# A change to a kernel

A Trainium2 kernel in raw Bass. Each change is traced through the code before it is run; then its result is given, and at the end why.

## The inputs

From the reference program:

~~~python
D_MODEL = 1024
BATCH = 1
SEQ = 128
DEPTH = 1
DEC_BATCH = 1
DEC_SEQ = 256
PAST_LEN = 128
GRID_W = 64
N_HEADS = 16
QK_NOPE_DIM = 64
QK_ROPE_DIM = 32
V_DIM = 64
Q_LORA = 384
KV_LORA = 256
ROPE_BASE = 10000.0
Q_BLOCK = 128
ATTN_SCALE = 1.0 / math.sqrt(QK_NOPE_DIM + QK_ROPE_DIM)
CONV_C = D_MODEL
CONV_K = 31
CONV_PAD = CONV_K // 2
N_EXPERTS = 64
TOP_K = 8
N_GROUPS = 8
TOPK_GROUPS = 4
EXPERT_FF = 256
ROUTED_SCALE = 2.5
EPS = 1e-6
N_MOD = 6
IN_COLS = Q_LORA + KV_LORA + QK_ROPE_DIM + 2 * CONV_C + 2 * D_MODEL
SPLITS = [Q_LORA, Q_LORA + KV_LORA, Q_LORA + KV_LORA + QK_ROPE_DIM,
          Q_LORA + KV_LORA + QK_ROPE_DIM + 2 * CONV_C]
kernel_name = "hybrid_mla_conformer_moe_dit_step"
_drawn_inputs = setup_inputs
def setup_inputs(seed: int = 0) -> dict:
    key = jax.random.key(seed)
    ks = iter(jax.random.split(key, 40))
    def nrm(shape, scale=1.0):
        return jax.random.normal(next(ks), shape, jnp.float32) * scale
    def gain(shape):
        return 1.0 + 0.05 * jax.random.normal(next(ks), shape, jnp.float32)
    L, D = DEPTH, D_MODEL
    return {
        'x_prompt': nrm((BATCH, SEQ, D)),
        'x_sample': nrm((DEC_BATCH, DEC_SEQ, D)),
        'cache_ckv': nrm((DEC_BATCH, L, PAST_LEN, KV_LORA)),
        'cache_krope': nrm((DEC_BATCH, L, PAST_LEN, QK_ROPE_DIM)),
        'c': nrm((DEC_BATCH, D)),
        'c_ctx': nrm((D,)),
        'mod_w': nrm((L, D, N_MOD * D), 0.5 * D ** -0.5),
        'mod_b': nrm((L, N_MOD * D), 0.02),
        'norm1_g': gain((L, D)),
        'w_in': nrm((L, D, IN_COLS), D ** -0.5),
        'q_norm_g': gain((L, Q_LORA)),
        'w_uq': nrm((L, Q_LORA, N_HEADS * (QK_NOPE_DIM + QK_ROPE_DIM)), Q_LORA ** -0.5),
        'kv_norm_g': gain((L, KV_LORA)),
        'w_ukv': nrm((L, KV_LORA, N_HEADS * (QK_NOPE_DIM + V_DIM)), KV_LORA ** -0.5),
        'w_o_attn': nrm((L, N_HEADS * V_DIM, D), (N_HEADS * V_DIM) ** -0.5),
        'conv_w': nrm((L, CONV_K, CONV_C), CONV_K ** -0.5),
        'conv_b': nrm((L, CONV_C), 0.02),
        'conv_ln_g': gain((L, CONV_C)),
        'conv_ln_b': nrm((L, CONV_C), 0.02),
        'w_pw2': nrm((L, CONV_C, D), CONV_C ** -0.5),
        'w_out': nrm((L, D, D), D ** -0.5),
        'norm2_g': gain((L, D)),
        'router_w': nrm((L, D, N_EXPERTS), D ** -0.5),
        'router_bias': nrm((L, N_EXPERTS), 0.01),
        'exp_w_gate': nrm((L, N_EXPERTS, D, EXPERT_FF), D ** -0.5),
        'exp_w_up': nrm((L, N_EXPERTS, D, EXPERT_FF), D ** -0.5),
        'exp_w_down': nrm((L, N_EXPERTS, EXPERT_FF, D), EXPERT_FF ** -0.5),
        'sh_w_gate': nrm((L, D, EXPERT_FF), D ** -0.5),
        'sh_w_up': nrm((L, D, EXPERT_FF), D ** -0.5),
        'sh_w_down': nrm((L, EXPERT_FF, D), EXPERT_FF ** -0.5),
        'final_g': gain((D,)),
    }
def setup_inputs(seed=0):
    import zlib
    import numpy as np
    out = dict(_drawn_inputs(seed))
    spreads = {}
    factors = {'cache_ckv': 3.012,
     'cache_krope': 4.772,
     'q_norm_g': 8.0,
     'conv_b': 4.098,
     'conv_ln_g': 2.872,
     'conv_ln_b': 4.268}
    for name, (base, spread) in spreads.items():
        noise = np.random.default_rng([zlib.crc32(name.encode()), seed]).standard_normal(out[name].shape)
        drawn = base * np.exp(spread * noise) if base else spread * noise
        out[name] = __import__('jax').numpy.asarray(drawn.astype(out[name].dtype))
    for name, factor in factors.items():
        out[name] = (out[name] * factor).astype(out[name].dtype)
    return out
~~~

## The kernel

This version passes the check below. Parts that the changes do not touch are left out, as marked.

~~~python
from contextlib import ExitStack
import concourse.bass as bass
from concourse import mybir
F32 = mybir.dt.float32
F32R = mybir.dt.float32r
I32 = mybir.dt.int32
ALU = mybir.AluOpType
ACT = mybir.ActivationFunctionType
AX = mybir.AxisListType.X
P = 128
D = 1024
KD = D // P
NT = 3
# ... lines 14 to 16 left out
H, ND, VD = 16, 64, 64
HD = ND + RD
SCALE = float(HD) ** -0.5
LATW = QL + KVL + RD
CK = 31
PAD = CK // 2
CW = 400
ZW = CW + CK - 1
NE, FF, TOPK, NG = 64, 256, 8, 8
EPS = 1e-6
# ... lines 27 to 29 left out
IW = 2048
NRAW, NHL = 4, 3
UNROLL = 8
NO_TOKEN = 4096
def constants():
# ... lines 35 to 38 left out
    pick = np.zeros((P, 2))
    pick[[2, 3, 4], 0] = 1
    pick[[0, 1, 4], 1] = 1
# ... lines 42 to 50 left out
    at, n = {}, 0
    for k, v in parts.items():
        at[k] = (n, n + v.shape[1])
        n += v.shape[1]
    return np.concatenate([np.asarray(v, np.float32) for v in parts.values()], axis=1), at
def front_items():
    it = [("mod", b, h) for b in range(4) for h in range(2)]
    it += [("lat", b, h) for b in range(2) for h in range(2)]
# ... lines 59 to 61 left out
    it += [("uk",), ("uv",)]
    it += [("mod", b, h) for b in range(4, 12) for h in range(2)]
    it += [("wo", j) for j in range(4)]
    it += [("pw2", j) for j in range(4)]
    it += [("wout", b, h) for b in range(2) for h in range(2)]
# ... lines 67 to 75 stand in the diff
        if j == 1:
            g += [("qnT", c) for c in range(3)] + [("ckT", c) for c in range(2)]
    g += [("gl", j) for j in range(16)]
    g += [("uq", b, t) for b in range(3) for t in range(NT)]
    g += [("krT",)]
# ... lines 81 to 83 left out
    for h in range(H + 3):
# ... lines 85 to 88 left out
        if h < H and h % 2 == 0:
            g += [("mod", 4 + h // 2)]
# ... lines 91 to 108 left out
def hybrid_step(nc, x_prompt, x_sample, cache_ckv, cache_krope, c, c_ctx, mod_w, mod_b, norm1_g, w_in,
                q_norm_g, w_uq, kv_norm_g, w_ukv, w_o_attn, conv_w, conv_b, conv_ln_g, conv_ln_b, w_pw2,
                w_out, norm2_g, router_w, router_bias, exp_w_gate, exp_w_up, exp_w_down,
                sh_w_gate, sh_w_up, sh_w_down, final_g, consts, at,
                y_prompt, y_sample, new_ckv, new_krope):
    items = front_items()
    item_no = {n: i for i, n in enumerate(items)}
    NI = len(items)
# ... lines 117 to 119 left out
    with ExitStack() as ctx:
        base = 16512
        def sb(name, shape, off_kb, dt=F32):
            return nc.alloc_sbuf_tensor_at(name, shape, dt, offset=base + int(off_kb * 1024))
        def sem(name):
            return ctx.enter_context(nc.semaphore(name))
        def dram(name, shape):
# ... lines 127 to 132 stand in the diff
        CN = consts.shape[1]
        con = sb("con", [P, CN], A)
        vt = sb("vt", [P, 64], A + 3.625)
        cwt = sb("cwt", [P, KD * CK], A + 3.875)
        stat = sb("stat", [P, 64], A + 5)
# ... lines 138 to 146 left out
        x = sb("x", [P, NT, D], A + 8)
# ... lines 148 to 152 left out
        lat = sb("lat", [P, NT + 1, LATW], A + 65)
# ... lines 154 to 158 left out
        modr1 = sb("modr1", [5, 4 * 512], A + 109)
        xn = sb("xn", [P, NT, D], A + 97)
        junk = sb("junk", [P, D], A + 117)
        vrow = sb("vrow", [P, P], A + 121)
        cwrow = sb("cwrow", [CK, D], A + 121.5)
# ... lines 164 to 235 left out
        fgr = sb("fgr", [P, D], A + 105)
        tjunk = sb("tjunk", [P, 512], A + 109)
        tout = [sb(f"tout{i}", [P, D], A + 113 + 4 * i) for i in range(2)]
        sig_d = dram("sig_d", [16, P, T])
        h2_d = dram("h2_d", [T, D])
        x1_d = dram("x1_d", [P, NT, D])
        g2_d = dram("g2_d", [P, 2, D])
        y_d = dram("y_d", [T * TOPK, D])
        sh_d = dram("sh_d", [P, NT, D])
# ... lines 245 to 250 left out
        def cst_of(name, rows=P):
            a, b = at[name]
            return con[0:rows, a:b]
        ident, before, ones, iota = (cst_of(n) for n in ("ident", "before", "ones", "iota"))
        cosv = cst_of("cos").rearrange("p (t a f) -> p t a f", t=2, a=2)
        sinv = cst_of("sin").rearrange("p (t a f) -> p t a f", t=2, a=2)
# ... lines 257 to 266 stand in the diff
        seq = {"a": 0, "v": 0, "p": 0}
        vt_done, cst_done = sem("vt_done"), sem("cst_done")
        ssq_done, rms_v, rms_a, rstd_done, xn_done = (sem(n) for n in ("ssq_done", "rms_v", "rms_a", "rstd_done", "xn_done"))
        ab1_done, pos_done, var_step, pv_half = sem("ab1_done"), sem("pos_done"), sem("var_step"), sem("pv_half")
        f_done, fhi_done, flo_done = sem("f_done"), sem("fhi_done"), sem("flo_done")
# ... lines 272 to 280 left out
        mod_done = sem("mod_done")
# ... lines 282 to 316 left out
        def got(eng, g):
            b, n = use[g]
            eng.wait_ge(filled[b], n + 1)
            return psum[b]
# ... lines 321 to 343 left out
        halves = [n for n in items if n[0] in ("mod", "lat", "wout", "shgu") and n[-1] == 0]
        def wait_used(eng, i):
            n = items[i]
# ... lines 347 to 350 left out
            if kind in ("lat", "uq", "wout"):
                last = (kind, a, 2)
            elif kind in ("gate", "wo", "pw2"):
                last = ({"gate": "gl"}.get(kind, kind), 2 * a + 1)
            else:
                last = {"mod": ("mod", a), "conv": ("cg", a), "uk": ("uk", 7), "uv": ("uv", 3, 1),
                        "router": ("rt", 2), "shgu": ("shgu", 2), "shd": ("shd", 2, 1)}[kind]
            got(eng, last)
        def wait_pt_used(eng, h):
            if h % 2:
                got(eng, ("pv", h // 2))
# ... lines 362 to 369 stand in the diff
            return eng.value_load(rounds_i[0:1, 0:1], min_val=NE // UNROLL - 2, max_val=ROUNDS * NE // UNROLL - 2) + 1
        def in_order(eng, step):
            eng.wait_ge(rtab_done, 1)
            last = rounds_of(eng)
            for k in range(UNROLL):
# ... lines 375 to 385 left out
        def item_shape(n):
            return {"mod": (4, 512), "lat": (4, 336), "conv": (8, 256), "gate": (8, 256), "uq": (3, 512),
                    "uk": (2, 1024), "uv": (2, 1024), "wo": (8, 256), "pw2": (8, 256), "wout": (4, 512),
                    "router": (8, 64), "shgu": (4, 512), "shd": (2, 1024)}[n[0]]
        def cut(tile, n):
            k, w = item_shape(n)
            return tile[:, 0:k * w].rearrange("p (k n) -> p k n", k=k)
        def hl(n):
            i = (item_no[n] - NI) % NHL
            return cut(hi[i], n), cut(lo[i], n)
        def cond_of(t):
            return 0 if t == 0 else 1
# ... lines 398 to 412 stand in the diff
                    _, b, h = n
                    return mod_w[0, 512 * h:512 * h + 512, 512 * b:512 * b + 512]
                if kind == "lat":
                    _, b, h = n
                    return w_in[0, 512 * h:512 * h + 512, 336 * b:336 * b + 336]
                if kind == "gate":
                    return w_in[0, :, LATW + 2048 + 256 * n[1]:LATW + 2048 + 256 * n[1] + 256]
                if kind == "uq":
                    return w_uq[0, :, 512 * n[1]:512 * n[1] + 512]
                if kind in ("wo", "pw2"):
                    return {"wo": w_o_attn, "pw2": w_pw2}[kind][0, :, 256 * n[1]:256 * n[1] + 256]
                if kind == "wout":
                    _, b, h = n
                    return w_out[0, 512 * h:512 * h + 512, 512 * b:512 * b + 512]
# ... lines 427 to 468 stand in the diff
                    sp.wait_ge(sgs_out[1], 16 * 8)
                    sp.wait_ge(pv_out, KD)
                    sp.dma_start(siga[:, :, :], sig_d[0:8].rearrange("j p t -> p j t")).then_inc(siga_in, 16)
                    sp.dma_start(sigc[:, :, :], sig_d[8:16].rearrange("j p t -> p j t")).then_inc(sigc_in, 16)
                if items[i] == ("wout", 0, 1):
# ... lines 474 to 494 left out
            def load_down(i, k):
# ... lines 496 to 499 left out
                sp.dma_start(raw[s][:, :], sv).then_inc(xraw_in[s], 16)
# ... lines 501 to 505 left out
            sp.wait_ge(lo_done, NI - 2)
            load_gate_up(0, 0)
            sp.wait_ge(lo_done, NI - 1)
            load_down(0, 0)
            sp.wait_ge(lo_done, NI)
# ... lines 511 to 540 left out
            for t in range(NT):
                sp.wait_ge(y_done, t + 1)
                dst = y_prompt[0] if t == 0 else y_sample[0, (t - 1) * P:t * P, :]
                sp.dma_start(dst, tout[t % 2][:, :]).then_inc(y_out[t % 2], 16)
# ... lines 545 to 548 left out
        def _(pool):
            pool.memset(zb[:, :, :], 0.0).then_inc(zpad_done, 1)
            pool.wait_ge(latn_done, 2 * NT)
            pool.dma_start(new_ckv[0, 0], lat[:, 0, QL:QL + KVL]).then_inc(cks_out, 16)
            pool.dma_start(new_krope[0, 0], lat[:, 0, QL + KVL:LATW]).then_inc(cks_out, 16)
            pool.wait_ge(krT_done, 1)
            pool.tensor_copy(kT[ND:HD, 1:H, :], kT[ND:HD, 0:1, :].to_broadcast([RD, H - 1, 512])).then_inc(krep_done, 1)
            pool.wait_ge(xn_done, NT)
            pool.dma_start(modr2[4:5, :], mod_b[:, 2048:6144]).then_inc(biasrow2_in, 16)
# ... lines 558 to 594 left out
                gather(0, k)
            in_order(pool, step)
        @block.scalar
        def _(act):
            def split(i):
# ... lines 600 to 610 stand in the diff
            link(act, "a", act.activation(silc[:, :], vt[:, V_C:V_C + 16], ACT.Silu))
            for cc in range(2):
# ... lines 613 to 640 stand in the diff
            for b in range(2):
                split(item_no[("lat", b, 0)] + 2)
                split(item_no[("lat", b, 1)] + 2)
                for t in range(NT):
                    p = got(act, ("lat", b, t))
                    act.activation(lat[:, t, 336 * b:336 * b + 336], p[:, 0:336], ACT.Copy).then_inc(lat_done, 1)
            act.wait_ge(lat_done, 2 * NT)
            for t in range(NT):
                act.activation(junk[:, 0:QL], lat[:, t, 0:QL], ACT.Square, accum_out=stat[:, 16 + t:17 + t]).then_inc(ssq_done, 1)
                act.wait_ge(ssq_done, NT + 2 * t + 1)
                act.activation(junk[:, 0:KVL], lat[:, t, QL:QL + KVL], ACT.Square, accum_out=stat[:, 19 + t:20 + t]).then_inc(ssq_done, 1)
                act.wait_ge(ssq_done, NT + 2 * t + 2)
            act.wait_ge(rms_v, 2)
            act.activation(stat[:, 32:38], stat[:, 24:30], ACT.Sqrt).then_inc(rms_a, 1)
            for j in range(KD):
                split(item_no[("conv", j)] + 2)
# ... lines 657 to 660 left out
                if j == 1:
                    for k in range(3):
                        act.wait_ge(f_done, KD + k + 1)
                        act.activation(qnh[:, k, :], ftmp[:, k % 2, :], ACT.Copy).then_inc(fhi_done, 1)
                    for k in range(2):
                        p = got(act, ("ckT", k))
                        act.activation(ckh[:, k, :], p[:, :], ACT.Copy).then_inc(fhi_done, 1)
# ... lines 668 to 680 left out
            for b in range(3):
                split(item_no[("uq", b)] + 2)
                for t in range(NT):
                    p = got(act, ("uq", b, t))
                    act.activation(qtok[:, t, 512 * b:512 * b + 512], p[:, :], ACT.Copy).then_inc(qtok_done, 1)
# ... lines 686 to 691 left out
            act.activation(kT[ND:HD, 0, :], p[0:RD, :], ACT.Copy).then_inc(krT_done, 1)
            for i in range(8):
                p = got(act, ("uk", i))
                act.activation(kT[0:ND, 2 * i, :], p[0:ND, :], ACT.Copy).then_inc(kT_done, 1)
                act.activation(kT[0:ND, 2 * i + 1, :], p[ND:P, :], ACT.Copy).then_inc(kT_done, 1)
            for h in range(0, H, 2):
                p = got(act, ("qT", h))
                act.activation(qT[:, h, :], p[0:HD, 0:T], ACT.Copy).then_inc(qT_act, 1)
            split(item_no[("uv",)] + 2)
            for kt in range(4):
                for b in range(2):
                    p = got(act, ("uv", kt, b))
                    act.activation(V[:, kt, 512 * b:512 * b + 512], p[:, :], ACT.Copy).then_inc(v_done, 1)
            def exps(h):
                for t in range(NT):
# ... lines 707 to 711 left out
                    act.activation(pr[:, h % 3, a:a + w], p[:, 0:w], ACT.Exp, scale=SCALE,
                                   bias=mx[:, h % 2, t:t + 1],
                                   accum_out=mx[:, h % 2, 4 + t:5 + t]).then_inc(exp_done, 1)
            for h in range(H + 4):
                if h < H:
                    exps(h)
                if h >= 4 and h % 2 == 0:
                    i = (h - 4) // 2
                    p = got(act, ("pv", i))
                    act.activation(aT[:, i, :], p[:, 0:T], ACT.Copy).then_inc(pv_out, 1)
# ... lines 722 to 726 left out
                if 2 <= h < H + 2:
# ... lines 728 to 730 left out
                    act.activation(pT[:, 0:512], p[:, :], ACT.Copy).then_inc(pTv_done, 1)
                    p = got(act, ("pT", h - 2, 1))
                    act.activation(pT[:, 512:896], p[:, 0:384], ACT.Copy).then_inc(pTa_done, 1)
            act.wait_ge(pv_out, KD)
            for k in range(KD):
                act.activation(aTh[:, k, :], aT[:, k, :], ACT.Copy).then_inc(ahi_done, 1)
            split(item_no[("wo", 0)] + 2)
            for k in range(KD):
# ... lines 739 to 741 left out
                act.activation(sq[:, k % 2, :], conv_out(k), ACT.Square).then_inc(sq_done, 1)
            split(item_no[("wo", 1)] + 2)
            act.wait_ge(lnv_done, 1)
            act.activation(sq[:, 1, :], sq[:, 0, :], ACT.Sqrt).then_inc(lns_done, 1)
            for k in range(KD):
# ... lines 747 to 749 left out
                for a, b, o in ((0, P, 0), (P + PAD, P + PAD + 2 * P, P)):
                    act.activation(zf[:, k % 2, o:o + b - a], conv_out(k)[:, a:b], ACT.Silu,
                                   scale=vt[:, V_LG + k:V_LG + k + 1], bias=vt[:, V_LB + k:V_LB + k + 1]).then_inc(zf_done, 1)
                act.wait_ge(zf_done, 2 * k + 2)
                act.activation(swished(k), zf[:, k % 2, :], ACT.Copy).then_inc(znh_done, 1)
            for j in (2, 3):
                split(item_no[("wo", j)] + 2)
            for j in range(4):
                split(item_no[("pw2", j)] + 2)
                for k in (2 * j, 2 * j + 1):
                    act.wait_ge(m_done, KD + k + 1)
                    act.activation(mh[:, k, :], m[:, k, :], ACT.Copy).then_inc(mh_done, 1)
            def rows_of(v, dst):
                for cc in range(2):
                    for b in range(2):
                        p = got(act, ("bc", v, cc, b))
                        act.activation(dst[:, cc, 512 * b:512 * b + 512], p[:, :], ACT.Copy).then_inc(bc_a, 1)
# ... lines 767 to 771 left out
            for t in range(NT):
# ... lines 773 to 775 left out
                act.activation(junk2[:, :], x1[:, t, :], ACT.Square, accum_out=stat[:, 40 + t:41 + t]).then_inc(ssq2_done, 1)
                act.wait_ge(r2v, t + 1)
                act.activation(stat[:, 48 + t:49 + t], stat[:, 44 + t:45 + t], ACT.Sqrt).then_inc(r2a, 1)
            rows_of(5, g2)
            for k in range(KD):
                p = got(act, ("h2T", k))
                act.activation(h2h[:, k, :], p[:, 0:T], ACT.Copy).then_inc(h2h_done, 1)
# ... lines 783 to 788 left out
            for t in range(NT):
                p = got(act, ("shgu", t))
                act.activation(shs[:, t, :], p[:, 0:FF], ACT.Silu).then_inc(shs_done, 1)
            def gate_up_hi(i, k, q):
# ... lines 793 to 796 left out
                src = raw[s][:, :].rearrange("p (w k n) -> p k w n", w=2, k=4)
                dst = hi[s][:, :].rearrange("p (k w n) -> p k w n", w=2, k=4)
                act.activation(dst, src, ACT.Copy).then_inc(ghi_done, 1)
            def down_hi(i, k):
# ... lines 801 to 804 left out
                act.activation(hi[s][:, :], raw[s][:, :], ACT.Copy).then_inc(dhi_done, 1)
            def turn_hi(i, k):
# ... lines 807 to 810 left out
                for b in range(2):
                    act.activation(xgh[k % 2][:, 4 * b:4 * b + 4, :],
                                   psum[2 + b][:, :].rearrange("p (k n) -> p k n", k=4), ACT.Copy).then_inc(xgh_done, 1)
            def gate_act(i, k):
# ... lines 815 to 818 left out
                act.activation(sg[:, :], psum[k % 2][:, 0:FF], ACT.Silu).then_inc(sg_done, 1)
            def hidden_hi(i, k):
# ... lines 821 to 824 left out
                act.activation(hdh[k % 2][:, :], psum[4][:, 0:FF], ACT.Copy).then_inc(hdh_done, 1)
            def rows_out(i, k):
# ... lines 827 to 831 left out
                act.activation(ys[k % 2][:, 512:D], psum[7][:, :], ACT.Copy).then_inc(ys_done, 1)
# ... lines 833 to 850 left out
            for t in range(NT):
                p = got(act, ("shT", t))
                act.activation(shTh[:, t, :], p[:, 0:FF], ACT.Copy).then_inc(shTh_done, 1)
            act.wait_ge(x1_out, 16)
            act.wait_ge(h2_done, NT)
            for t in range(NT):
                for b in range(2):
                    p = got(act, ("shd", t, b))
                    act.activation(shy[:, t, 512 * b:512 * b + 512], p[:, :], ACT.Copy).then_inc(shy_done, 1)
# ... lines 860 to 863 left out
            for t in range(NT):
                for b in range(2):
# ... lines 866 to 869 left out
                    act.activation(tjunk[:, :], tsum[t % 2][:, 512 * b:512 * b + 512], ACT.Square,
                                   accum_out=stat[:, 16 + n:17 + n]).then_inc(tss_done, 1)
                act.wait_ge(trv, t + 1)
                act.activation(stat[:, 60 + t:61 + t], stat[:, 57 + t:58 + t], ACT.Sqrt).then_inc(tra, 1)
        @block.vector
        def _(dve):
            def split(i):
                if i >= NI:
                    return
# ... lines 879 to 885 stand in the diff
                dve.tensor_tensor(cst[:, :].rearrange("p (k r) -> p k r", r=4)[:, :, 2 * cc + 1],
                                  silc[:, 8 * cc:8 * cc + 8],
# ... lines 888 to 905 stand in the diff
            for cc in range(2):
                dve.scalar_tensor_tensor(out=abv[:, 0, cc, :], in0=pv[:, 1, cc, :], scalar=1.0,
                                         in1=vt[:, V_G1:V_G1 + 8], op0=ALU.add, op1=ALU.mult).then_inc(ab1_done, 1)
# ... lines 909 to 914 stand in the diff
                for cc, a, b in ((0, 0, TC), (1, TC, T)):
                    ins = dve.tensor_scalar(ftmp[:, k % 2, a:b], p[:, a:b], abv[:, 0, cc, k:k + 1],
                                            abv[:, 1, cc, k:k + 1], ALU.mult, ALU.add)
                ins.then_inc(f_done, 1)
                if k:
                    dve.wait_ge(fhi_done, k)
                    dve.tensor_tensor(hTl[:, k - 1, :], ftmp[:, (k - 1) % 2, :], hTh[:, k - 1, :].bitcast(F32),
                                      ALU.subtract).then_inc(flo_done, 1)
            dve.wait_ge(fhi_done, KD)
            dve.tensor_tensor(hTl[:, KD - 1, :], ftmp[:, (KD - 1) % 2, :], hTh[:, KD - 1, :].bitcast(F32),
                              ALU.subtract).then_inc(flo_done, 1)
            for b in range(2):
                split(item_no[("lat", b, 0)] + 2)
                split(item_no[("lat", b, 1)] + 2)
            dve.wait_ge(small_in, 64)
            dve.wait_ge(ssq_done, 3 * NT)
            link(dve, "v", dve.tensor_scalar(stat[:, 24:27], stat[:, 16:19], 1.0 / QL, EPS, ALU.mult, ALU.add))
            dve.tensor_scalar(stat[:, 27:30], stat[:, 19:22], 1.0 / KVL, EPS, ALU.mult, ALU.add).then_inc(rms_v, 1)
            dve.wait_ge(rms_a, 2)
            dve.reciprocal(stat[:, 32:38], stat[:, 32:38]).then_inc(rstd_done, 1)
            dve.wait_ge(rstd_done, 2)
            for t in range(NT):
                dve.tensor_scalar(lat[:, t, 0:QL], lat[:, t, 0:QL], stat[:, 32 + t:33 + t], None, ALU.mult).then_inc(latn_done, 1)
                dve.scalar_tensor_tensor(out=lat[:, t, QL:QL + KVL], in0=lat[:, t, QL:QL + KVL],
                                         scalar=stat[:, 35 + t:36 + t], in1=gkv[:, :],
                                         op0=ALU.mult, op1=ALU.mult).then_inc(latn_done, 1)
# ... lines 941 to 956 left out
            dve.tensor_copy(kr[:, 0:RD], lat[:, 0, QL + KVL:LATW]).then_inc(kr_done, 1)
            taps = [(2 * q + n % 2, n // 2) for q in range(KD // 2) for n in range(2 * CK)]
            tap_no = {}
            def conv_tap(j, k):
                src, dst = zb[:, j + 1, k:k + CW], conv_out(j)
                wk = cwt[:, CK * j + k:CK * j + k + 1]
                if k == 0:
                    dve.wait_ge(z_done, j + 1)
                    if j >= 2:
                        dve.wait_ge(conv_step, tap_no[j - 2, CK - 1])
                        dve.wait_ge(conv_step, tap_no[j - j % 2 - 1, CK - 1])
# ... lines 968 to 981 left out
            for j in range(KD):
# ... lines 983 to 990 left out
                if j == 1:
                    for k in range(3):
                        p = got(dve, ("qnT", k))
                        dve.wait_ge(flo_done, KD + k - 1)
                        dve.tensor_scalar(ftmp[:, k % 2, :], p[:, 0:T], vt[:, V_QG + k:V_QG + k + 1], None,
                                          ALU.mult).then_inc(f_done, 1)
                        dve.wait_ge(fhi_done, KD + k + 1)
                        dve.tensor_tensor(qnl[:, k, :], ftmp[:, k % 2, :], qnh[:, k, :].bitcast(F32),
                                          ALU.subtract).then_inc(flo_done, 1)
                    for k in range(2):
                        p = got(dve, ("ckT", k))
                        dve.wait_ge(fhi_done, KD + 3 + k + 1)
                        dve.tensor_tensor(ckl[:, k, :], p[:, :], ckh[:, k, :].bitcast(F32),
                                          ALU.subtract).then_inc(flo_done, 1)
# ... lines 1005 to 1022 left out
            dve.tensor_copy(stat[:, 52:53], stat[:, 12:13]).then_inc(qrope_done, 1)
# ... lines 1024 to 1030 left out
            for h in range(H + 1):
                if h < H:
                    for t in range(NT):
# ... lines 1034 to 1040 left out
                        dve.tensor_scalar(mx[:, h % 2, t:t + 1], mx[:, h % 2, 8 + t:9 + t], -SCALE, None,
                                          ALU.mult).then_inc(nmax_done, 1)
# ... lines 1043 to 1058 left out
            def gated(k):
                p = got(dve, ("wo", k))
                dve.tensor_tensor(m[:, k, :], p[:, 0:T], siga[:, k, :], ALU.mult).then_inc(m_done, 1)
            p = got(dve, ("mean",))
            dve.wait_ge(conv_step, KD * CK)
            for k in range(KD):
                dve.scalar_tensor_tensor(out=conv_out(k), in0=p[:, 0:CW], scalar=-1.0 / D, in1=conv_out(k),
                                         op0=ALU.mult, op1=ALU.add).then_inc(cen_done, 1)
# ... lines 1067 to 1073 left out
            dve.tensor_scalar(sq[:, 0, :], p[:, 0:CW], 1.0 / D, EPS, ALU.mult, ALU.add).then_inc(lnv_done, 1)
            dve.wait_ge(lns_done, 1)
            link(dve, "v", dve.reciprocal(lnr[:, :], sq[:, 1, :]))
            for k in range(KD):
                dve.tensor_tensor(conv_out(k), conv_out(k), lnr[:, :], ALU.mult).then_inc(zn_done, 1)
# ... lines 1079 to 1092 left out
            for j in range(4):
                split(item_no[("pw2", j)] + 2)
                for k in (2 * j, 2 * j + 1):
                    p = got(dve, ("pw2", k))
                    link(dve, "v", dve.tensor_tensor(mt[:, k % 2, :], p[:, 0:T], sigc[:, k, :], ALU.mult))
                    dve.tensor_tensor(m[:, k, :], m[:, k, :], mt[:, k % 2, :], ALU.add).then_inc(m_done, 1)
# ... lines 1099 to 1101 left out
            for cc in range(2):
                for b in range(2):
                    g = ("bc", 4, cc, b)
                    p = got(dve, g)
                    dve.scalar_tensor_tensor(out=a2[:, cc, 512 * b:512 * b + 512], in0=p[:, :], scalar=1.0,
                                             in1=g2row[:, 512 * b:512 * b + 512], op0=ALU.add,
                                             op1=ALU.mult).then_inc(bc_v, 1)
            def normed2(t):
                dve.wait_ge(ssq2_done, t + 1)
                dve.tensor_scalar(stat[:, 44 + t:45 + t], stat[:, 40 + t:41 + t], 1.0 / D, EPS, ALU.mult, ALU.add).then_inc(r2v, 1)
# ... lines 1112 to 1119 left out
                dve.tensor_tensor(v, v, b2[:, cc, :].rearrange("t (p c) -> t p c", c=KD), ALU.add).then_inc(h2_done, 1)
            dve.wait_ge(xr_in, 32)
            dve.wait_ge(bc_a, 8)
            for b in range(2):
                split(item_no[("wout", b, 0)] + 2)
                split(item_no[("wout", b, 1)] + 2)
                for t in range(NT):
# ... lines 1127 to 1132 left out
                    dve.tensor_tensor(x1[:, t, cols], x1[:, t, cols], xt[:, u, :], ALU.add).then_inc(x1_done, 1)
# ... lines 1134 to 1205 left out
            def list_of(i, k):
# ... lines 1207 to 1215 left out
                dve.tensor_reduce(gsl[:, k % UNROLL:k % UNROLL + 1], p[:, 2:4], AX, ALU.add).then_inc(list_done, 1)
# ... lines 1217 to 1222 left out
            dve.tensor_scalar(rounds_i[:, :], rounds_f[:, 3:4], float(NE // UNROLL), -2.0, ALU.mult, ALU.add).then_inc(rtab_done, 1)
            for t in range(NT):
# ... lines 1225 to 1227 left out
                dve.tensor_tensor(shh[:, t, :], p[:, FF:2 * FF], shs[:, t, :], ALU.mult).then_inc(shh_done, 1)
# ... lines 1229 to 1237 left out
            def gate_up_lo(i, k, q):
                j, s = i * UNROLL + k, 3 * (k % 2) + q
                dve.wait_ge(ghi_done, 2 * j + (q + 1))
                src = raw[s][:, :].rearrange("p (w k n) -> p k w n", w=2, k=4)
                h, l = (v[s][:, :].rearrange("p (k w n) -> p k w n", w=2, k=4) for v in (hi, lo))
                dve.tensor_tensor(l, src, h.bitcast(F32), ALU.subtract).then_inc(glo_done, 1)
            def down_lo(i, k):
                j, s = i * UNROLL + k, 3 * (k % 2) + 2
                dve.wait_ge(dhi_done, j + 1)
                dve.tensor_tensor(lo[s][:, :], raw[s][:, :], hi[s][:, :].bitcast(F32), ALU.subtract).then_inc(dlo_done, 1)
# ... lines 1248 to 1254 left out
            def hidden(i, k):
# ... lines 1256 to 1259 left out
                dve.scalar_tensor_tensor(out=hd[k % 2][:, :], in0=psum[k % 2][:, FF:2 * FF],
                                         scalar=gsl[:, k % UNROLL:k % UNROLL + 1], in1=sg[:, :],
                                         op0=ALU.mult, op1=ALU.mult).then_inc(hd_done, 1)
# ... lines 1263 to 1292 left out
            def summed(n):
# ... lines 1294 to 1303 left out
                dve.tensor_tensor(ts, ts, sl[:, TOPK, :], ALU.add).then_inc(tsum_done, 1)
# ... lines 1305 to 1308 left out
                dve.tensor_tensor(ts, ts, tx[t % 2][:, cols], ALU.add).then_inc(t2_done, 1)
            def normed(t):
# ... lines 1311 to 1313 left out
                dve.tensor_scalar(stat[:, 57 + t:58 + t], stat[:, 54 + t:55 + t], 1.0 / D, EPS, ALU.mult, ALU.add).then_inc(trv, 1)
# ... lines 1315 to 1318 left out
                dve.scalar_tensor_tensor(out=tout[t % 2][:, :], in0=tsum[t % 2][:, :], scalar=stat[:, 60 + t:61 + t],
                                         in1=fgr[:, :], op0=ALU.mult, op1=ALU.mult).then_inc(y_done, 1)
# ... lines 1321 to 1326 left out
        def _(pe):
            order = iter(groups)
            def begin(g):
                assert next(order) == g, g
                b, n = use[g]
                if n:
                    pe.wait_ge(*read_by(groups[8 * (n - 1) + b]))
                return psum[b]
            def end(g, ins):
                ins.then_inc(filled[use[g][0]], 1)
# ... lines 1337 to 1340 left out
            def item(n):
                pe.wait_ge(lo_done, item_no[n] + 1)
                return hl(n)
            def turn(out, src):
                n = src.shape[0]
                return pe.transpose(out, src, ident[0:n, 0:n])
            def mod_half(p, b, h):
                wh, wl = item(("mod", b, h))
                for k in range(4):
                    c4 = cst[:, 4 * (4 * h + k):4 * (4 * h + k) + 4]
                    pe.matmul(p[0:4, :], c4, wh[:, k, :], start=(h == 0 and k == 0), stop=False)
                    ins = pe.matmul(p[0:4, :], c4, wl[:, k, :], start=False, stop=(h == 1 and k == 3))
                if h == 0:
# ... lines 1354 to 1399 stand in the diff
                p = begin(g)
                for k in range(KD):
                    ins = mm3(p[:, 0:T], wh[:, k, col:col + P], wl[:, k, col:col + P], ah(k) if callable(ah) else ah[:, k, :], al[:, k, :],
                              k == 0, k == KD - 1)
                end(g, ins)
            for j in range(KD):
# ... lines 1406 to 1408 left out
                if j == 1:
                    pe.wait_ge(latn_done, 2 * NT)
                    for k in range(3):
                        p = begin(("qnT", k))
                        for t in range(NT):
                            ins = turn(p[:, P * t:P * t + P], lat[:, t, P * k:P * k + P])
                        end(("qnT", k), ins)
                    pe.wait_ge(small_in, 64)
                    for k in range(2):
                        p = begin(("ckT", k))
                        for t in range(4):
                            ins = turn(p[:, P * t:P * t + P], lat[:, t, QL + P * k:QL + P * k + P])
# ... lines 1421 to 1425 left out
            pe.wait_ge(flo_done, KD + 5)
# ... lines 1427 to 1509 left out
            pe.wait_ge(conv_step, KD * CK)
# ... lines 1511 to 1532 left out
            pe.wait_ge(mod_done, 12)
            pe.wait_ge(biasrow2_in, 16)
            a, _ = at["pick_rows"]
# ... lines 1536 to 1547 left out
            for b in range(2):
                ps = [begin(("wout", b, t)) for t in range(NT)]
                for h in range(2):
                    wh, wl = item(("wout", b, h))
                    for t in range(NT):
                        for k in range(4):
                            kk = 4 * h + k
# ... lines 1555 to 1576 left out
            def shared_half(h):
                wh, wl = item(("shgu", h))
                for t in range(NT):
                    for k in range(4):
                        kk = 4 * h + k
# ... lines 1582 to 1644 left out
            def gate_up(i, k):
# ... lines 1646 to 1649 left out
                for q in range(2):
# ... lines 1651 to 1653 left out
                    for c4 in range(4):
                        kk = 4 * q + c4
# ... lines 1656 to 1699 left out
def kernel(**inputs):
# ... lines 1701 to 1704 left out
    table, at = constants()
# ... lines 1706 to 1711 left out
    consts = nc.dram_tensor("in_constants_dram", table.shape, F32, kind="ExternalInput").ap()
# ... lines 1713 to 1716 left out
~~~

## The check

Each version is built for the chip and then run in the instruction-level simulator with its race detector on. The run must end, and the outputs must be finite and agree with the reference within bounds. A version can fail by a data race, a semaphore race, a deadlock, NaN or inf, wrong values, a read of memory that it has not written, or a refusal by the build. The simulator fills memory that was never written with NaN and refuses most reads of bytes that still belong to an earlier tile. The race detector takes semaphore waits and drains, with what follows from them, as order. Queue order serves between TensorE's matmuls and transposes, except in the row-tile case below; on another engine it does not order a compute instruction's write after an earlier compute instruction's read, whatever the distance. It also counts as data races, when nothing orders them, two engines on one PSUM bank and 32-partition quadrant, reads included; two matmuls from different row tiles of one tiling mode into one bank and quadrant; and two Pool instructions in which different Q7 cores both read or both write the same 16 partitions, the cores being counted from each operand's start partition. A wait on an engine's compute instruction covers its earlier compute instructions. Most reads of SBUF or PSUM bytes last written under another tensor's name are refused, padding included.

## Change 1, to the kernel above

~~~diff
--- before.py
+++ after.py
@@ -67,9 +67,8 @@
     it += [("router",), ("shgu", 0), ("shgu", 1), ("shd",)]
     return it
 def psum_groups():
-    g = [("vt",), ("cw",)]
-    g += [("mod", b) for b in range(4)] + [("modc",)]
-    g += [("hT", c) for c in range(KD)]
+    g = [("vt",), ("mod", 0), ("cw",), ("mod", 1), ("modc",), ("mod", 2)]
+    g += [("hT", c) for c in range(5)] + [("mod", 3)] + [("hT", c) for c in range(5, KD)]
     g += [("lat", b, t) for b in range(2) for t in range(NT)]
     for j in range(KD):
         g += [("ca", j), ("cg", j)]
@@ -127,6 +126,7 @@
             return nc.dram_tensor(name, shape, F32, kind="Internal").ap()
         psum = [ctx.enter_context(nc.psum_tensor(f"bank{i}", [P, 512], F32)) for i in range(8)]
         raw = [sb(f"raw{i}", [P, IW], 8 * i) for i in range(4)]
+        mraw = [sb(f"mraw{i}", [P, IW], 80 + 65 + 8 * i) for i in range(4)]
         hi = [sb(f"hi{i}", [P, IW], 32 + 8 * i, F32R) for i in range(3)]
         lo = [sb(f"lo{i}", [P, IW], 56 + 8 * i, F32R) for i in range(3)]
         A = 80
@@ -257,10 +257,11 @@
         token = cst_of("token")
         V_G1, V_CB, V_LG, V_LB, V_QG, V_C = 0, 8, 16, 24, 32, 35
         small_in = sem("small_in")
-        rows_in = sem("rows_in")
+        rows_in, con_in, cw_in = sem("rows_in"), sem("con_in"), sem("cw_in")
         x_in = sem("x_in")
         biasrow1_in, biasrow2_in = sem("biasrow1_in"), sem("biasrow2_in")
-        raw_in = [sem(f"raw_in{i}") for i in range(6)]
+        raw_in = [sem(f"raw_in{i}") for i in range(4)]
+        mraw_in = [sem(f"mod_raw_in{i}") for i in range(4)]
         hi_done, lo_done, half_used = sem("hi_done"), sem("lo_done"), sem("half_used")
         filled = [sem(f"bank_filled{i}") for i in range(8)]
         act_seq, dve_seq, pool_seq = sem("act_seq"), sem("dve_seq"), sem("pool_seq")
@@ -362,8 +363,12 @@
             else:
                 eng.wait_ge(pv_half, h // 2 + 1)
         loads = {"conv": 2, "uk": 2, "uv": 2, "shgu": 2}
-        def raw_count(i):
-            return 16 * sum(loads.get(items[q][0], 1) for q in range(i % NRAW, i + 1, NRAW))
+        def raw_of(i):
+            if 4 <= i < 8:
+                return mraw[i - 4], mraw_in[i - 4], 16
+            s = (i - NI) % NRAW
+            held = [q for q in range(i % NRAW, i + 1, NRAW) if not 4 <= q < 8]
+            return raw[s], raw_in[s], 16 * sum(loads.get(items[q][0], 1) for q in held)
         def uses(i, k):
             return i * (UNROLL // 2) + (k // 2 + 1)
         def rounds_of(eng):
@@ -398,15 +403,6 @@
         block = ctx.enter_context(nc.Block())
         @block.sync
         def _(sp):
-            sp.dma_start(con[:, :], consts).then_inc(rows_in, 16)
-            for src, r in ((norm1_g, V_G1), (conv_b, V_CB), (conv_ln_g, V_LG), (conv_ln_b, V_LB),
-                           (q_norm_g, V_QG)):
-                n = src.shape[-1] // P
-                sp.dma_start(vrow[r:r + n, :], src[0].rearrange("(a b) -> a b", b=P)).then_inc(rows_in, 16)
-            sp.dma_start(vrow[V_C:V_C + 8, :], c[0].rearrange("(a b) -> a b", b=P)).then_inc(rows_in, 16)
-            sp.dma_start(vrow[V_C + 8:V_C + 16, :], c_ctx.rearrange("(a b) -> a b", b=P)).then_inc(rows_in, 16)
-            sp.dma_start(cwrow[:, :], conv_w[0]).then_inc(rows_in, 16)
-            sp.dma_start(modr1[4:5, :], mod_b[:, 0:2048]).then_inc(biasrow1_in, 16)
             def src_of(n):
                 kind = n[0]
                 if kind == "mod":
@@ -427,42 +423,45 @@
                 return None
             def load(i):
                 n = items[i]
-                s = (i - NI) % NRAW
-                if i >= NRAW:
+                tile, landed, _ = raw_of(i)
+                if i >= 12:
                     sp.wait_ge(lo_done, i - NRAW + 1)
-                dst = cut(raw[s], n)
+                elif i >= 8:
+                    sp.wait_ge(lo_done, i - 7)
+                dst = cut(tile, n)
                 src = src_of(n)
                 if src is not None:
-                    sp.dma_start(dst, src.rearrange("(k p) n -> p k n", p=P)).then_inc(raw_in[s], 16)
+                    sp.dma_start(dst, src.rearrange("(k p) n -> p k n", p=P)).then_inc(landed, 16)
                 elif n[0] == "conv":
                     j = n[1]
                     for half in range(2):
                         a = LATW + 1024 * half + P * j
                         sp.dma_start(dst[:, :, P * half:P * half + P],
-                                     w_in[0, :, a:a + P].rearrange("(k p) n -> p k n", p=P)).then_inc(raw_in[s], 16)
+                                     w_in[0, :, a:a + P].rearrange("(k p) n -> p k n", p=P)).then_inc(landed, 16)
                 elif n[0] in ("uk", "uv"):
                     o = 0 if n[0] == "uk" else ND
                     w = w_ukv[0].rearrange("(k p) (h n) -> p k h n", p=P, h=H)
                     for k in range(2):
                         sp.dma_start(dst[:, k, :].rearrange("p (h n) -> p h n", h=H),
-                                     w[:, k, :, o:o + ND]).then_inc(raw_in[s], 16)
+                                     w[:, k, :, o:o + ND]).then_inc(landed, 16)
                 elif n[0] == "router":
-                    sp.dma_start(dst, router_w[0].rearrange("(p k) n -> p k n", k=KD)).then_inc(raw_in[s], 16)
+                    sp.dma_start(dst, router_w[0].rearrange("(p k) n -> p k n", k=KD)).then_inc(landed, 16)
                 elif n[0] == "shgu":
                     for w, src2 in enumerate((sh_w_gate, sh_w_up)):
                         v = src2[0].rearrange("(p k) n -> p k n", k=KD)[:, 4 * n[1]:4 * n[1] + 4, :]
-                        sp.dma_start(dst[:, :, FF * w:FF * w + FF], v).then_inc(raw_in[s], 16)
+                        sp.dma_start(dst[:, :, FF * w:FF * w + FF], v).then_inc(landed, 16)
                 elif n[0] == "shd":
-                    sp.dma_start(dst, sh_w_down[0].rearrange("(p k) n -> p k n", k=2)).then_inc(raw_in[s], 16)
-            for i in range(4):
-                load(i)
+                    sp.dma_start(dst, sh_w_down[0].rearrange("(p k) n -> p k n", k=2)).then_inc(landed, 16)
+            load(0)
             sp.dma_start(x[:, 0, :], x_prompt[0]).then_inc(x_in, 16)
             sp.dma_start(x[:, 1:3, :], x_sample[0].rearrange("(t p) d -> p t d", p=P)).then_inc(x_in, 16)
+            for i in range(1, 12):
+                load(i)
             sp.dma_start(gkv[:, :], kv_norm_g.partition_broadcast(P)).then_inc(small_in, 16)
             sp.dma_start(rbias[:, :], router_bias.partition_broadcast(P)).then_inc(small_in, 16)
             sp.dma_start(lat[:, 3, QL:QL + KVL], cache_ckv[0, 0]).then_inc(small_in, 16)
             sp.dma_start(kr[:, 3 * RD:4 * RD], cache_krope[0, 0]).then_inc(small_in, 16)
-            for i in range(4, NI):
+            for i in range(12, NI):
                 load(i)
                 if items[i] == ("wo", 3):
                     sp.wait_ge(sgs_out[0], 16 * 8)
@@ -600,11 +599,23 @@
                 if i >= NI:
                     return
                 n = items[i]
-                act.wait_ge(raw_in[(i - NI) % NRAW], raw_count(i))
+                tile, landed, count = raw_of(i)
+                act.wait_ge(landed, count)
                 if i >= NHL:
                     wait_used(act, i - NHL)
                 k, w = item_shape(n)
-                act.activation(hi[(i - NI) % NHL][:, 0:k * w], raw[(i - NI) % NRAW][:, 0:k * w], ACT.Copy).then_inc(hi_done, 1)
+                act.activation(hi[(i - NI) % NHL][:, 0:k * w], tile[:, 0:k * w], ACT.Copy).then_inc(hi_done, 1)
+            ident_a, ident_b = at["ident"]
+            act.dma_start(con[:, ident_a:ident_b], consts[:, ident_a:ident_b]).then_inc(rows_in, 16)
+            act.dma_start(vrow[V_C:V_C + 8, :], c[0].rearrange("(a b) -> a b", b=P)).then_inc(rows_in, 16)
+            act.dma_start(vrow[V_C + 8:V_C + 16, :], c_ctx.rearrange("(a b) -> a b", b=P)).then_inc(rows_in, 16)
+            for src, r in ((norm1_g, V_G1), (conv_b, V_CB), (conv_ln_g, V_LG), (conv_ln_b, V_LB),
+                           (q_norm_g, V_QG)):
+                n = src.shape[-1] // P
+                act.dma_start(vrow[r:r + n, :], src[0].rearrange("(a b) -> a b", b=P)).then_inc(rows_in, 16)
+            act.dma_start(modr1[4:5, :], mod_b[:, 0:2048]).then_inc(biasrow1_in, 16)
+            act.dma_start(con[:, ident_b:CN], consts[:, ident_b:CN]).then_inc(con_in, 16)
+            act.dma_start(cwrow[:, :], conv_w[0]).then_inc(cw_in, 16)
             p = got(act, ("vt",))
             act.activation(vt[:, 0:51], p[:, 0:51], ACT.Copy).then_inc(vt_done, 1)
             act.wait_ge(vt_done, 1)
@@ -613,28 +624,36 @@
                 ins = act.activation(cst[:, :].rearrange("p (k r) -> p k r", r=4)[:, :, 2 * cc],
                                      silc[:, 8 * cc:8 * cc + 8], ACT.Copy)
                 ins.then_inc(cst_done, 1)
-            p = got(act, ("cw",))
-            act.activation(cwt[:, :], p[:, 0:KD * CK], ACT.Copy).then_inc(vt_done, 1)
-            split(0)
-            split(1)
             def mod_rows(b, dst):
                 g = ("mod", b)
                 p = got(act, g)
                 act.activation(dst, p[0:4, :], ACT.Copy).then_inc(mod_done, 1)
-            for b in range(4):
-                split(item_no[("mod", b, 0)] + 2)
-                split(item_no[("mod", b, 1)] + 2)
+            def early_rows(b):
                 mod_rows(b, modr1[0:4, 512 * b:512 * b + 512])
-                if b == 0:
-                    act.wait_ge(x_in, 32)
-                    for t in range(NT):
-                        if t:
-                            act.wait_ge(ssq_done, t)
-                        act.activation(junk[:, :], x[:, t, :], ACT.Square,
-                                       accum_out=stat[:, t:t + 1]).then_inc(ssq_done, 1)
-                if b == 1:
-                    act.wait_ge(rms_v, 1)
-                    act.activation(stat[:, 8:11], stat[:, 4:7], ACT.Sqrt).then_inc(rms_a, 1)
+            split(0)
+            act.wait_ge(x_in, 32)
+            for t in range(NT):
+                if t:
+                    act.wait_ge(ssq_done, t)
+                act.activation(junk[:, :], x[:, t, :], ACT.Square,
+                               accum_out=stat[:, t:t + 1]).then_inc(ssq_done, 1)
+            split(1)
+            act.wait_ge(rms_v, 1)
+            act.activation(stat[:, 8:11], stat[:, 4:7], ACT.Sqrt).then_inc(rms_a, 1)
+            split(2)
+            split(3)
+            early_rows(0)
+            p = got(act, ("cw",))
+            act.activation(cwt[:, :], p[:, 0:KD * CK], ACT.Copy).then_inc(vt_done, 1)
+            split(4)
+            split(5)
+            early_rows(1)
+            split(6)
+            split(7)
+            early_rows(2)
+            split(8)
+            early_rows(3)
+            split(9)
             for c8 in range(KD):
                 act.wait_ge(f_done, c8 + 1)
                 act.activation(hTh[:, c8, :], ftmp[:, c8 % 2, :], ACT.Copy).then_inc(fhi_done, 1)
@@ -879,7 +898,8 @@
                 n = items[i]
                 dve.wait_ge(hi_done, i + 1)
                 k, w = item_shape(n)
-                dve.tensor_tensor(lo[(i - NI) % NHL][:, 0:k * w], raw[(i - NI) % NRAW][:, 0:k * w],
+                tile, _, _ = raw_of(i)
+                dve.tensor_tensor(lo[(i - NI) % NHL][:, 0:k * w], tile[:, 0:k * w],
                                   hi[(i - NI) % NHL][:, 0:k * w].bitcast(F32), ALU.subtract).then_inc(lo_done, 1)
             dve.wait_ge(cst_done, 2)
             for cc in range(2):
@@ -888,18 +908,16 @@
                                   cst[:, :].rearrange("p (k r) -> p k r", r=4)[:, :, 2 * cc].bitcast(F32),
                                   ALU.subtract).then_inc(cst_done, 1)
             split(0)
+            dve.wait_ge(ssq_done, NT)
+            dve.tensor_scalar(stat[:, 4:7], stat[:, 0:3], 1.0 / D, EPS, ALU.mult, ALU.add).then_inc(rms_v, 1)
             split(1)
-            for i in range(8):
-                split(i + 2)
-                if i == 1:
-                    dve.wait_ge(ssq_done, NT)
-                    dve.tensor_scalar(stat[:, 4:7], stat[:, 0:3], 1.0 / D, EPS, ALU.mult, ALU.add).then_inc(rms_v, 1)
-                if i == 3:
-                    dve.wait_ge(rms_a, 1)
-                    dve.reciprocal(stat[:, 12:15], stat[:, 8:11]).then_inc(rstd_done, 1)
-                    dve.wait_ge(rstd_done, 1)
-                    for t in range(NT):
-                        dve.tensor_scalar(xn[:, t, :], x[:, t, :], stat[:, 12 + t:13 + t], None, ALU.mult).then_inc(xn_done, 1)
+            dve.wait_ge(rms_a, 1)
+            dve.reciprocal(stat[:, 12:15], stat[:, 8:11]).then_inc(rstd_done, 1)
+            dve.wait_ge(rstd_done, 1)
+            for t in range(NT):
+                dve.tensor_scalar(xn[:, t, :], x[:, t, :], stat[:, 12 + t:13 + t], None, ALU.mult).then_inc(xn_done, 1)
+            for i in range(2, 9):
+                split(i)
             p = got(dve, ("modc",))
             pv = p[:, 0:32].rearrange("p (v k c) -> p v c k", v=2, c=2)
             abv = ab1[:, :].rearrange("p (v c k) -> p v c k", v=2, c=2)
@@ -909,6 +927,8 @@
             dve.tensor_copy(abv[:, 1, :, :], pv[:, 0, :, :]).then_inc(ab1_done, 1)
             dve.wait_ge(ab1_done, 3)
             for k in range(KD):
+                if k == 3:
+                    split(9)
                 p = got(dve, ("hT", k))
                 if k >= 2:
                     dve.wait_ge(flo_done, k - 1)
@@ -1354,46 +1374,64 @@
                     ins.then_inc(half_used, 1)
                 else:
                     end(("mod", b), ins)
-            pe.wait_ge(rows_in, 16 * 9)
+            pe.wait_ge(rows_in, 16 * 8)
             p = begin(("vt",))
             end(("vt",), turn(p[:, 0:51], vrow[0:51, :]))
+            def column_part(b):
+                pe.wait_ge(mod_done, b + 1)
+                for k4 in range(4):
+                    q = 4 * b + k4
+                    ins = pe.matmul(columns[:, 2 * q:2 * q + 2], modr1[0:5, P * q:P * q + P], cst_of("pick", 5),
+                                    start=True, stop=True)
+                return ins
+            def turn_hidden_rows(k):
+                p = begin(("hT", k))
+                for t in range(NT):
+                    ins = turn(p[:, P * t:P * t + P], xn[:, t, P * k:P * k + P])
+                end(("hT", k), ins)
+            pe.wait_ge(cst_done, 4)
+            p = begin(("mod", 0))
+            mod_half(p, 0, 0)
+            mod_half(p, 0, 1)
+            pe.wait_ge(cw_in, 16)
             p = begin(("cw",))
             for k in range(KD):
                 ins = turn(p[:, CK * k:CK * k + CK], cwrow[:, P * k:P * k + P])
             end(("cw",), ins)
-            pe.wait_ge(cst_done, 4)
-            for b in range(4):
-                p = begin(("mod", b))
-                for h in range(2):
-                    mod_half(p, b, h)
-            pe.wait_ge(mod_done, 4)
+            p = begin(("mod", 1))
+            mod_half(p, 1, 0)
+            columns = begin(("modc",))
+            pe.wait_ge(con_in, 16)
             pe.wait_ge(biasrow1_in, 16)
-            p = begin(("modc",))
-            for v in range(2):
-                for k in range(KD):
-                    ins = pe.matmul(p[:, 2 * (KD * v + k):2 * (KD * v + k) + 2],
-                                    modr1[0:5, D * v + P * k:D * v + P * k + P], cst_of("pick", 5),
-                                    start=True, stop=True)
-            end(("modc",), ins)
+            column_part(0)
+            mod_half(p, 1, 1)
+            p = begin(("mod", 2))
+            mod_half(p, 2, 0)
+            column_part(1)
+            mod_half(p, 2, 1)
             pe.wait_ge(xn_done, NT)
-            for k in range(KD):
-                p = begin(("hT", k))
-                for t in range(NT):
-                    ins = turn(p[:, P * t:P * t + P], xn[:, t, P * k:P * k + P])
-                end(("hT", k), ins)
+            for k in range(5):
+                turn_hidden_rows(k)
+            p = begin(("mod", 3))
+            mod_half(p, 3, 0)
+            column_part(2)
+            mod_half(p, 3, 1)
+            end(("modc",), column_part(3))
+            for k in range(5, KD):
+                turn_hidden_rows(k)
             for b in range(2):
                 ps = [begin(("lat", b, t)) for t in range(NT)]
                 for h in range(2):
                     wh, wl = item(("lat", b, h))
-                    for t in range(NT):
-                        for k in range(4):
-                            kk = 4 * h + k
-                            if b == 0 and t == 0:
-                                pe.wait_ge(flo_done, kk + 1)
+                    for k in range(4):
+                        kk = 4 * h + k
+                        if b == 0:
+                            pe.wait_ge(flo_done, kk + 1)
+                        for t in range(NT):
                             ins = mm3(ps[t][:, 0:336], hTh[:, kk, P * t:P * t + P], hTl[:, kk, P * t:P * t + P],
                                       wh[:, k, :], wl[:, k, :], kk == 0, kk == 7)
-                        if h:
-                            end(("lat", b, t), ins)
+                            if kk == 7:
+                                end(("lat", b, t), ins)
                     if not h:
                         ins.then_inc(half_used, 1)
             def by_channel(g, wh, wl, col, ah, al):
~~~

### Trace

1. The diff, hunk by hunk.
 - `psum_groups`: new order vt, mod0, cw, mod1, modc, mod2, hT0-4, mod3, hT5-7; this moves the bank numbers.
 - `mraw`: four new SBUF tensors at `80 + 65 + 8 * i` KB.
 - Semaphores: `con_in`, `cw_in`, `mraw_in[4]`; `raw_in` falls from 6 to 4.
 - `raw_of`: items 4-7 use `mraw`, other items use `raw`.
 - SP: constant and row loads leave; `load` gets new waits; order is load(0), x, load(1..11), four small loads, load(12..).
 - ACT: issues the constant DMAs; `split` uses `raw_of`; the splits, the squares and the row copies are reordered.
 - DVE: split reads `tile`; norm work comes earlier; `split(9)` moves to k == 3.
 - PE: `modc` is built in four parts; hT is split 5 + 3; the lat loops are interchanged.

2. Row counts. ACT increments `rows_in` for the identity, c, c_ctx and five vectors, which is 8, and PE waits `16 * 8`. `con_in` and `cw_in` have one DMA each and PE waits 16 for both. PE transposes `vrow` with `ident`, which is in the first batch. `cst_of("pick", 5)` is read after `con_in`, on the assumption that its columns lie in the second part; if `pick` preceded `ident`, the second DMA would not cover it. The offsets of `parts` are left out, so only the printed span `ident_b:CN` is known.

3. Banks, eight in rotation: vt 0, mod0 1, cw 2, mod1 3, modc 4, mod2 5, hT0 6, hT1 7, hT2 0, hT3 1, hT4 2, mod3 3, hT5 4, hT6 5, hT7 6. PE begins in exactly this order, so `assert next(order) == g` holds. mod3 waits for mod1 to be read, hT5 for modc, hT7 for hT0. The four `column_part` calls write columns 8b to 8b+7 of bank 4, each with `start=True`. The Trainium skill's PSUM page says such a start clears bits and not data, and nothing accumulates there, so the earlier columns survive.

4. Is there a cycle? ACT split(3) needs item 0 used, split(4) item 1, split(8) item 5, split(9) item 6. PE uses items 0 and 1 for mod0, and 2, 3 for mod1, before asking for 4. `column_part(0)` needs `mod_done >= 1`, which ACT gives by `early_rows(0)` after split(3), needing only mod0. `column_part(1)` needs `early_rows(1)`, which follows split(5); split(5) needs item 2, whose use PE has issued. `column_part(2)` needs `early_rows(2)` after split(7), which needs item 4, used in mod2. `column_part(3)` needs `early_rows(3)` after split(8), which needs item 5. DVE does splits 2-8 before `got(dve, ("modc",))`; split 8 does not need modc. hT5 waits for modc's readers, which DVE reaches then. hT7 waits for the read of hT0, which follows. DVE's split(9) at k == 3 needs ACT's split(9), placed before the hT copies and needing only mod3's first half. No cycle appears.

5. Slot counts. Item 0 and item 8 share a `raw` slot, since both are 0 mod 4. `held` for item 8 is {0, 8}, giving 32, and item 4 is excluded as it increments `mraw_in[0]`. load(8) waits `lo_done >= 1`, so DVE has read item 0; load(11) waits `lo_done >= 4`; load(12) waits `lo_done >= 9`, so item 8 is done. The `raw` slots themselves are safe.

6. What shares bytes with `mraw`? `A = 80`, so `mraw` covers A+65 to A+97: mraw0 A+65..73, mraw1 A+73..81, mraw2 A+81..89, mraw3 A+89..97. `xn` starts at A+97 and `modr1` at A+109, so these only touch or lie beyond. `lat = sb("lat", [P, NT + 1, LATW], A + 65)` starts at the same place. LATW is 384 + 256 + 32 = 672, matching two blocks of 336. Four rows of 672 fp32 are 10752 bytes, so lat covers all of mraw0 and the first 2560 bytes of mraw1. Lines 154 to 158 may place more tensors there; they are left out.

7. When is lat first written? ACT's own lat copies come after the mod work of items 0-7: `got(act, ("lat", b, t))` follows PE's use of items 0-7 and the lo of each. Those are ordered after the reads of `mraw`.

8. Another writer is SP: `sp.dma_start(lat[:, 3, QL:QL + KVL], cache_ckv[0, 0]).then_inc(small_in, 16)`. Row 3 starts at byte 3 * 672 * 4 = 8064; QL adds 1536; the write spans 9600 to 10624 of the lat range. mraw1 spans 8192 to 16384 there, so the DMA hits mraw1 bytes 1408 to 2432 in each partition. Item 5, ("mod", 2, 1), has shape (4, 512), filling all 8192 bytes of mraw1, and the struck bytes are elements 352 to 607, all live weights.

9. Does any wait hold this DMA until item 5 is consumed? SP's stream before it is load(0), two x loads, load(1) to load(11), gkv, rbias. The waits in `load` are `elif i >= 8: sp.wait_ge(lo_done, i - 7)`, at most 4 for i = 11. `if i >= 12` begins only with load(12), after the small loads. Item 5 is consumed when DVE's split(5) brings `lo_done` to 6. `lo_done >= 4` means items 0 to 3 only.

10. Could `lo_done >= 4` imply item 5 was read some other way? ACT's order is split(3), `early_rows(0)`, cw, split(4), split(5). Split(5) waits for `mraw_in[1]` and for item 2 used. DVE's fourth lo follows split(3) but can finish before any of the rest, so ACT's read of mraw1 is not before the wait. DVE reads mraw1 still later.

11. Is the DMA at least ordered after load(5)'s own write? Both are on SP, but nothing on SP waits for `mraw_in[1]`. The Trainium skill's DMA page says DMAs through one queue are not ordered at completion; only the full semaphore count is. So the lat write is unordered with load(5)'s write, with ACT's read in split(5) and with DVE's read there.

12. Effects besides the race. If the cache rows land first on the bytes, either load(5) erases them or the split reads cache values as weights. A refusal for bytes under another name is also possible, depending on timing. The absence of order holds on every schedule. In the earlier version those weights lived in `raw`, away from lat, so the early small loads harmed nothing.

13. Remaining places. The PE lat loop now accumulates three banks together, kk from 0 to 7, each bank started at kk == 0 and ended at kk == 7; for b == 0, `flo_done` is awaited per kk before all three tiles. `stat` columns 4:7 and 8:11 are handed over by `rms_v` and `rms_a` as before. Both close. The addresses of `zb`, `gkv` and `kr` are left out and are not judged.

14. Weighing. Step 9 gives a definite missing order: the cached-ckv DMA writes bytes of mraw1 while item 5 may still be landing or be unread, since SP has waited for `lo_done >= 4` where 6 would be needed. A foreign-name read or wrong weights are consequences that depend on timing. The forecast is a data race in SBUF between that DMA and item 5's load or split.

Verdict before the run: it fails with a data race (chance of passing: 4 in 100).

### Result

The version failed with a data race.

~~~text
RaceCondition: Single-core race (core 0)
WRITE(lat_82) without proper synchronization with prior op READ(mraw1_54) which is Activation instruction #27, but this WRITE is only synchronized with Activation instructions through #23. The current op is SDMA packets on HWDGE queue of SP (qSPDynamicHW) engines 0,1,2,3,4,5,6,7,8,9,10,11,12,13,14,15 (#16 on engine 0).
Prior Instruction I-1268 : ACT Activation wait:S[half_used]>=2 out=[dt.float32r@hi0_57_set:[[2048, 128], [1, 2048]]] in=[dt.float32@mraw1_54_set:[[2048, 128], [1, 2048]], 0, 1, 0] func=ActivationFunctionType.Copy  update:S[hi_done]++1
Current Instruction I-209 :  SP DMACopy out=[dt.float32@lat_82_set+2400:[[2688, 128], [1, 256]]] in=[dt.float32@in_cache_ckv_dram_set:[[256, 128], [1, 256]]] queue=qSPDynamicHW mode=Copy oob_is_err=True cce_op=AluOpType.bypass single_packet=False ant_dge_precooked=True  update:S[small_in]+=16
~~~

## Trying a fix

Steps 8 to 10 found it. `WRITE(lat_82)` at element 2400 is the cached-ckv load, and ACT's `READ(mraw1_54)` behind `half_used>=2` is `split(5)`. The write follows ACT only through #23; the read is #27. SP must wait until every `mraw` tile has been consumed.

~~~diff
--- before.py
+++ after.py
@@ -458,4 +458,5 @@
             for i in range(1, 12):
                 load(i)
+            sp.wait_ge(lo_done, 8)
             sp.dma_start(gkv[:, :], kv_norm_g.partition_broadcast(P)).then_inc(small_in, 16)
             sp.dma_start(rbias[:, :], router_bias.partition_broadcast(P)).then_inc(small_in, 16)
~~~

`lo_done >= 8` follows DVE's reads of items 0 to 7, and through `hi_done` ACT's reads and the landed loads. The wait also covers `gkv`, `rbias` and `kr`, whatever their left-out addresses. No cycle appears: splits 0 to 7 need only loads already issued, and `small_in` is awaited later. `load(12)` asks for nine anyway. The remaining risk is another left-out tensor under `mraw` with an early writer, such as `zb` or `modr2`, which the first fault may have hidden. Chance of passing: 80 in 100.

The patched version passed the check.

The run confirms that waiting for `lo_done` 8 closes the race and brings no deadlock; the patched version was not run on a chip. It adds more order than the printed overlap needs. The cause's "every `mraw` tile" asks too much: `lat` reaches only `mraw0` and `mraw1`, so 6 covers it. The addresses of `gkv`, `rbias` and `kr` are left out, so whether those loads need 8 cannot be told. "whatever their left-out addresses" holds only against the accesses to `mraw`; the wait would not cover an overlap with bytes that are used later. "need only loads already issued" is false: `split(7)` also waits for PE's use of item 4.

## Why change 1 failed

The deciding rule comes from the check's text: waits and drains, with what follows from them, make the order. Before the change no wait protected these small loads; the addresses did, since the weights lay in `raw`, below 32 KB, and `lat` starts at 145 KB.

A chip can be harmed: cache values that land on the bytes before `split(5)` reads them may stand as weights. The Trainium skill's DMA page leaves DMAs through one engine unordered in completion, so load(5) may also overwrite them.

The trace in hindsight. The forecast was right. Step 9 decided it, with the byte range of step 8.

Step 4 is false where it says `split(9)` is "needing only mod3's first half". Its own wait is for item 6, but ACT issues `early_rows(3)` before it, and that needs `("mod", 3)` filled, both halves. PE gets there through `column_part(2)` and item 7, so still no cycle appears.

Step 2's `pick` columns rest on left-out offsets, and step 13's unjudged addresses on left-out lines. The patched version's pass settles the cycle and `pick` doubts for this check. The missing order with load(5)'s landing and DVE's read, in step 11, is supplied by the same wait.

To carry over. When a new staging buffer is laid over a tensor at a fixed address, compute the byte range of every early write into that tensor and check that waits and drains, with what follows from them, order it after the last use of the overlapped bytes, not merely after earlier items.
